# A change to a kernel

A Trainium2 kernel in raw Bass. Each change is traced through the code before it is run; then its result is given, and at the end why.

## The inputs

From the reference program:

~~~python
D_MODEL = 1024
BATCH = 1
SEQ = 256
DEPTH = 1
CHUNK = 64
D_RNN = 1024
RNN_BLOCKS = 16
RNN_BLOCK_DIM = D_RNN // RNN_BLOCKS
CONV_WIDTH = 4
LRU_C = 8.0
N_HEADS = 16
N_KV_HEADS = 4
HEAD_DIM = 64
D_ATTN = N_HEADS * HEAD_DIM
D_KV = N_KV_HEADS * HEAD_DIM
IDX_HEADS = 8
IDX_DIM = 64
TOPK_MAX = 256
D_FF = 4 * D_MODEL
N_BRANCHES = 2
EPS = 1e-6
SPLITS = (D_RNN, D_RNN, D_ATTN, D_KV, D_KV, IDX_HEADS * IDX_DIM, IDX_DIM, IDX_HEADS, N_BRANCHES * D_MODEL)
D_IN = D_RNN + D_RNN + D_ATTN + D_KV + D_KV + IDX_HEADS * IDX_DIM + IDX_DIM + IDX_HEADS + N_BRANCHES * D_MODEL
ATTN_HEADS = 4
QK_DIM = 64
V_DIM = 2 * QK_DIM
ATTN_WIDTH = ATTN_HEADS * V_DIM
ROPE_DIM = QK_DIM // 4
ROPE_THETA = 500000.0
Q_BLOCK = 128
HYENA_WIDTH = D_MODEL // 2
HYENA_ORDER = 2
FILTER_BANDS = 16
FILTER_EMB = 2 * FILTER_BANDS + 1
FILTER_HIDDEN = 64
DECAY_TARGET = 1e-2
FAST_DECAY_PCT = 0.3
SLOW_DECAY_PCT = 1.5
Q_COLS = ATTN_HEADS * 2 * QK_DIM
K_COLS = ATTN_HEADS * 2 * QK_DIM
def setup_inputs(seed=0):
    out = dict(first_inputs(seed))
    for name, value in second_inputs(seed + 1).items():
        if name != "x":
            out[name + "_2"] = value
    return out
def setup_inputs(seed=0):
    import zlib
    import numpy as np
    out = dict(_drawn_inputs(seed))
    spreads = {}
    factors = {'norm1_w': 2.788,
     'rg_ba': 8.0,
     'rg_bx': 8.0,
     'q_norm_w': 8.0,
     'k_norm_w': 8.0,
     'idx_k_norm_w': 3.891,
     'gate_b': 8.0,
     'norm2_w': 2.713,
     'norm1_g_2': 6.416,
     'short_conv_b_2': 8.0,
     'q_norm_g_2': 35.842,
     'k_norm_g_2': 42.098,
     'lambda_q1_2': 64.0,
     'lambda_k1_2': 32.542,
     'lambda_q2_2': 6.429,
     'lambda_k2_2': 200.0,
     'subln_g_2': 58.568,
     'filt_w1_2': 3.664,
     'filt_b1_2': 8.0,
     'filt_w2_2': 3.409,
     'filt_b2_2': 8.0,
     'filt_w3_2': 3.402,
     'filt_b3_2': 8.0,
     'filt_w_out_2': 3.257,
     'filt_freq_2': 8.0,
     'norm2_g_2': 23.841}
    for name, (base, spread) in spreads.items():
        noise = np.random.default_rng([zlib.crc32(name.encode()), seed]).standard_normal(out[name].shape)
        drawn = base * np.exp(spread * noise) if base else spread * noise
        out[name] = __import__('jax').numpy.asarray(drawn.astype(out[name].dtype))
    for name, factor in factors.items():
        out[name] = (out[name] * factor).astype(out[name].dtype)
    return out
~~~

## The kernel

This version passes the check below. Parts that the changes do not touch are left out, as marked.

~~~python
import math
from contextlib import ExitStack
import numpy as np
import concourse.bass as bass
from concourse import mybir
F32 = mybir.dt.float32
F32R = mybir.dt.float32r
ALU = mybir.AluOpType
ACT = mybir.ActivationFunctionType
AX = mybir.AxisListType
P = 128
T = 256
TT = T // P
D = 1024
KD = D // P
# ... lines 16 to 27 left out
UNIT = 4096
RING = 2
PIECE = 4
PIECES = 4
UNIT_PIECES = UNIT // (PIECE * P)
# ... lines 33 to 97 left out
def two_layers(nc, I, table, cols, out):
    with ExitStack() as ctx:
        sems = {}
        def S(name):
            if name not in sems:
                sems[name] = ctx.enter_context(nc.semaphore(name.replace(" ", "_")))
            return sems[name]
# ... lines 105 to 111 left out
        xT, hT = xh[:, 0:KD, :], xh[:, KD:2 * KD, :]
        with nc.sbuf_tensor("parts", [P, 8192], F32R) as parts:
            pass
        parts_room = sb("parts_room", [P, 8192])
        h_part = [parts[:, i * KD * T:(i + 1) * KD * T].rearrange("p (k t) -> p k t", k=KD) for i in range(2)]
        w_part = [parts[:, 4096 + i * 2048:6144 + i * 2048].rearrange("p (b k c) -> p b k c", b=PIECES, k=PIECE)
# ... lines 118 to 252 left out
        L2 = len(units)
# ... lines 254 to 258 left out
        MOE = len(units)
        MOE_UNITS = 3 * KD
        decay_end = cols["decay"][0] + cols["decay"][1]
        moe_room = [cst[:, decay_end - UNIT:decay_end], ring[:, (L2 + 10) % RING, :], ring[:, (L2 + 11) % RING, :],
                    area(19968, UNIT), xh.rearrange("p k t -> p (k t)"), parts_room[:, 0:UNIT],
                    parts_room[:, UNIT:2 * UNIT], area(0, UNIT)]
        MOE_RING = len(moe_room)
        loaded = [S(f"ring slot {s} loaded") for s in range(RING)]
        last_loaded = {L2 + 12 + i: S(f"last unit {i} loaded") for i in range(2)}
        moe_loaded = [S(f"expert ring slot {s} loaded") for s in range(MOE_RING)]
        def moe_slot(u):
            return moe_room[u % MOE_RING].rearrange("p (e c) -> p e c", e=GROUP)
        def slot_view(n, k):
            room = parts_room[:, (n - L2 - 12) * UNIT:(n - L2 - 11) * UNIT] if n in last_loaded else ring[:, n % RING, :]
            return room.rearrange("p (k c) -> p k c", k=k)
# ... lines 274 to 279 stand in the diff
            return ap.rearrange("(r c) -> r c", c=P)
        vec_loads = []
        for name, key in (("norm1", "norm1_w"), ("conv_b", "conv_b"), ("ba", "rg_ba"), ("bx", "rg_bx"), ("lam", "rg_lambda"),
                          ("norm2", "norm2_w"), ("norm1_2", "norm1_g_2"), ("norm2_2", "norm2_g_2"),
                          ("sconv_b", "short_conv_b_2")):
            vec_loads.append((name, rows(I[key][0])))
        for name, key in (("conv_w", "conv_w"), ("gate_b", "gate_b"), ("sconv_w", "short_conv_w_2")):
            vec_loads.append((name, I[key][0].rearrange("j (r c) -> (j r) c", c=P)))
        for name, key in (("qn", "q_norm_w"), ("kn", "k_norm_w"), ("ikn", "idx_k_norm_w"), ("qn2", "q_norm_g_2"),
                          ("kn2", "k_norm_g_2"), ("fb1", "filt_b1_2"), ("fb2", "filt_b2_2"), ("fb3", "filt_b3_2"),
                          ("freq", "filt_freq_2")):
            vec_loads.append((name, I[key]))
        vec_loads.append(("subln", I["subln_g_2"]))
        vec_loads = ([v for v in vec_loads if VEC[v[0]] < ROWS_A], [v for v in vec_loads if VEC[v[0]] >= ROWS_A])
        block = ctx.enter_context(nc.Block())
        use = [0] * 8
        bank_of, dense_at, used_at = {}, {}, {}
        seq = {"bank": 0, "dense": 0}
        def done(job):
            return S(dense_at[job][0]), dense_at[job][1]
        split_halves = [(n, h) for n in range(6, 12) for h in range(2)]
        LATE = len(split_halves)
        split_halves += [(n, h) for n in (14, 15, 16, 17) for h in range(2)]
        HALF_PIECES = 2 * KD // PIECE
        first_piece = {nh: HALF_PIECES * s for s, nh in enumerate(split_halves)}
# ... lines 305 to 311 stand in the diff
        def _(pe):
            def take(b, job):
                if use[b]:
                    pe.wait_ge(emptied[b], use[b])
                use[b] += 1
                bank_of[job] = (b, use[b])
                return bank[b]
            def wait_taken(job):
                b, n = bank_of[job]
                pe.wait_ge(emptied[b], n)
            def mm(o, l, r, first=True, last=True):
                return nc.tensor.matmul(o, lhsT=l, rhs=r, start=first, stop=last)
            def slot_ready(n):
                if n in last_loaded:
                    pe.wait_ge(last_loaded[n], 16)
                    return
                pe.wait_ge(loaded[n % RING], 16 * (n // RING + 1))
            def dense_bank(job):
                b = seq["bank"] % 4
                seq["bank"] += 1
                return take(b, job)
            def dense_done(ins, job):
                seq["dense"] += 1
                dense_at[job] = ("dense", seq["dense"])
                used_at[job[0]] = ("dense", seq["dense"])
                ins.then_inc(S("dense"), 1)
            def dense(n, h, src, nk=8):
                if h == 0:
                    slot_ready(n)
                w = slot_view(n, nk)
                ps = dense_bank((n, h))
                for t in range(2):
                    for k in range(nk):
                        c = (2 * h + t) * P
                        last = mm(ps[:, t * T:t * T + T], w[:, k, c:c + P], src[:, k, :], k == 0, k == nk - 1)
                dense_done(last, (n, h))
            def dense_split(n, h, h_set):
                ps = dense_bank((n, h))
                for t in range(2):
                    for q in range(KD // PIECE):
                        p = first_piece[(n, h)] + 2 * t + q
                        pe.wait_ge(S("pieces split"), p + 1)
                        for k in range(PIECE):
                            kk = PIECE * q + k
                            if t == 0:
                                pe.wait_ge(S("h split"), KD * h_set + kk + 1)
                            for m, (a, b) in enumerate(((0, 0), (0, 1), (1, 0))):
                                last = mm(ps[:, t * T:t * T + T], w_part[a][:, p % PIECES, k, :], h_part[b][:, kk, :],
# ... lines 360 to 365 stand in the diff
                ps = bank[bank_of[(n, h)][0]]
                o = ps[:, t * T:t * T + hi - lo] if hi - lo == T else ps[:, :]
                for k in range(KD):
                    last = mm(o, src[:, k, t * P:t * P + P], w[:, k, lo:hi], k == 0, k == KD - 1)
                return last
            def norm_stats(n):
                ps = take(5, ("stats", n))
                for k in range(KD):
                    pe.wait_ge(S("squares"), n * KD + k + 1)
                    last = mm(ps[:, 0:T], mean_d, hT[:, k, :], k == 0, k == KD - 1)
                last.then_inc(S("norm stats"), 1)
            def head_stats(i, n=512):
                ps = take(7, ("heads", i))
                pe.wait_ge(S("head squares"), i + 1)
                mm(ps[:, 0:n], mean_64, sqr[:, i % 2, 0:n]).then_inc(S("head stats"), 1)
            pe.wait_ge(S("tables loaded"), 16)
            pe.wait_ge(S("x loaded"), 16)
            for b in range(4):
                ps = take(4 + b, ("x", b))
                for k in (2 * b, 2 * b + 1):
                    for t in range(TT):
# ... lines 387 to 398 left out
            def filter_layer(l):
# ... lines 400 to 406 left out
                mm(ps[0:64, 0:T], w, src).then_inc(S("filter layer"), 1)
            norm_stats(0)
            pe.wait_ge(S("normed"), KD)
            dense(0, 0, hT)
            turn_vectors(1, ROWS_B)
            filter_layer(0)
            dense_bank((0, 1))
            for t in range(TT):
                last = token_major(0, 1, t, hT, 256, 512)
            dense_done(last, (0, 1))
            pe.wait_ge(S("indexer weights loaded"), 16)
            ps = take(4, "ik")
            for h in range(2):
                for k in range(KD):
                    last = mm(ps[64 * h:64 * h + 64, 0:T], ikiw[:, k, 0:64], hT[:, k, :], k == 0, k == KD - 1)
            last.then_inc(S("ik"), 1)
            ps = take(5, "iw")
            for t in range(TT):
                for k in range(KD):
                    last = mm(ps[:, 8 * t:8 * t + 8], hT[:, k, t * P:t * P + P], ikiw[:, k, 64:72], k == 0, k == KD - 1)
# ... lines 427 to 429 left out
            dense(1, 0, hT)
            head_stats(1, T)
            dense(1, 1, hT)
            filter_layer(2)
            def index_scores(a):
# ... lines 435 to 440 left out
                mm(ps[:, 0:2 * keys], iqT[:, t, q * P:q * P + P], ikpad[:, :, 0:keys]).then_inc(S("index scores"), 1)
            dense(2, 0, hT)
            for a in range(4):
                index_scores(a)
            dense(2, 1, hT)
# ... lines 446 to 448 left out
            dense(3, 0, hT)
            head_stats(3)
            dense(3, 1, hT)
            head_stats(4)
            dense(4, 0, hT)
            head_stats(5)
            dense(4, 1, hT)
            dense(5, 0, hT)
            dense(5, 1, hT)
            def att_scores(a):
# ... lines 459 to 462 left out
                for i in range(2):
                    ps = take(4 + i, ("att", a, i))
                    mm(ps[:, 0:2 * keys], qT[:, 2 * g + i, q * P:q * P + P], kpad[:, g, :, 0:keys])\
# ... lines 466 to 473 left out
            def att_out(a):
# ... lines 475 to 479 left out
                for h in range(2):
                    for kt in range(q + 1):
                        last = mm(ps[64 * h:64 * h + 64, 0:T], vtok[:, kt, g * 64:g * 64 + 64],
# ... lines 483 to 485 left out
            for a in range(8):
                att_scores(a)
                dense_split(*halves.pop(0), 0)
                att_turn(a)
                if a % 2:
                    dense_split(*halves.pop(0), 0)
                att_out(a)
            for k in range(KD):
# ... lines 494 to 497 left out
                mm(ps[:, 0:T], wa[:, k, :], xc[:, k, :])
                mm(ps[:, T:2 * T], wx[:, k, :], xc[:, k, :]).then_inc(S("rg"), 1)
            for a in range(8):
                wait_taken(("out", a))
            for n in (12, 13):
                for h in range(2):
                    dense(n, h, yatt)
            def filters(o):
                for jt in range(2):
                    for d in range(2):
                        ps = take(4 + 2 * jt + d, ("filter out", o, jt, d))
                        c = o * 1024 + d * 512
                        mm(ps[:, :], hid3[0:64, jt * P:jt * P + P], fwo[0:64, c:c + 512]).then_inc(S("filter out"), 1)
            def spectrum(o):
                pe.wait_ge(S("filter halves"), 2 * (o + 1))
                for m in range(5):
                    ps = take((4, 6, 7)[m % 3], ("spec", o, m))
                    src = fdif if m in (2, 3) else fsum
                    for jt in range(2):
                        if m < 4:
                            last = mm(ps[:, :], fwd[:, jt, m * P:m * P + P], src[:, o, jt, :], jt == 0, jt == 1)
                        else:
                            last = mm(ps[0:1, :], fwd[:, jt, T:T + 1], src[:, o, jt, :], jt == 0, jt == 1)
# ... lines 521 to 524 left out
            dense_split(14, 0, 1)
            dense_split(14, 1, 1)
            filters(1)
            dense_split(15, 0, 1)
            dense_split(15, 1, 1)
            pe.wait_ge(S("late tables loaded"), 16)
            spectrum(0)
            dense_split(16, 0, 2)
            dense_split(16, 1, 2)
            spectrum(1)
            dense_split(17, 0, 2)
            dense_split(17, 1, 2)
            norm_stats(1)
            ub = at["ff in"] = list(use)
            with pe.Fori(0, 4, 1) as i:
                for j in range(4):
                    pe.wait_ge(emptied[j], i + ub[j])
                    for t in range(2):
                        for q in range(KD // PIECE):
                            p = 4 * j + 2 * t + q
                            pe.wait_ge(S("pieces split"), i * 16 + (FF_PIECES + p + 1))
                            for k in range(PIECE):
                                kk = PIECE * q + k
                                if p < 2:
                                    pe.wait_ge(S("h split"), 3 * KD + kk + 1)
                                for m, (a, b) in enumerate(((0, 0), (0, 1), (1, 0))):
                                    last = mm(bank[j][:, t * T:t * T + T], w_part[a][:, p % PIECES, k, :], h_part[b][:, kk, :],
                                              kk == 0 and m == 0, kk == KD - 1 and m == 2)
                            last.then_inc(S("pieces used"), 1)
# ... lines 554 to 556 left out
            with pe.Fori(0, 4, 1) as i:
                for c in range(2):
                    pe.wait_ge(emptied[c], i + ub[c])
                    for q in range(UNIT_PIECES):
                        p = UNIT_PIECES * c + q
                        pe.wait_ge(S("pieces split"), i * 16 + (FF_PIECES + FF_IN_PIECES + p + 1))
                        pe.wait_ge(S("hidden split"), 2 * (q + 1))
                        for k in range(PIECE):
                            kk = PIECE * q + k
                            for m, (a, b) in enumerate(((0, 0), (0, 1), (1, 0))):
                                last = mm(bank[c][:, 0:T], w_part[a][:, p % PIECES, k, :], f_part[b][:, kk, :],
                                          kk == 0 and m == 0, kk == 31 and m == 2)
                        last.then_inc(S("pieces used"), 1)
            for b in range(2):
                use[b] += 4
            norm_stats(2)
# ... lines 573 to 579 stand in the diff
                mm(ps[:, :], C("perm"), rot).then_inc(S("rotated"), 1)
            def turn_hy(w):
                pe.wait_ge(S("short conv"), 4 * w + 4)
                for t in range(TT):
                    ps = take(4 + t, ("hy turn", w, t))
                    for k in range(4):
                        last = nc.tensor.transpose(ps[:, k * P:k * P + P], hyc[:, 4 * w + k, t * P:t * P + P], ident)
                    last.then_inc(S("hy turned"), 1)
            def to_freq(o, banks):
                for t in range(TT):
                    if o == 0:
                        wait_taken(("hy turn", 0, t))
                    else:
                        wait_taken(("hy time", 0, t))
                for m in range(2):
                    for part in range(2):
                        ps = take(banks[m][part], ("freq", o, m, part))
                        for t in range(TT):
                            c = part * T + m * P
                            last = mm(ps[:, :], fwd[:, t, c:c + P], ztok[:, t, :], t == 0, t == 1)
                        last.then_inc(S("freq"), 1)
            def to_time(o, banks):
                pe.wait_ge(S("products"), 2 * (o + 1))
                for t in range(2):
                    ps = take(banks[t], ("hy time", o, t))
                    if o == 0:
                        for m in range(4):
                            last = mm(ps[:, :], inv[:, m, t * P:t * P + P], ya[:, m, :], m == 0, m == 3)
                    else:
                        for c in range(2):
                            for m in range(4):
# ... lines 611 to 636 stand in the diff
                pe.wait_ge(S("heads roped"), 4)
                ps = take(4, ("att2", a))
                mm(ps[:, :], q2[:, h, q * P:q * P + P], kpad2[:, h, :, :]).then_inc(S("att2 scores"), 1)
            def att2_turn(a):
                pe.wait_ge(S("probs2"), a + 1)
                ps = take(5, ("turn2", a))
                for kt in range(TT):
                    last = nc.tensor.transpose(ps[:, kt * P:kt * P + P], prob2[:, 0, kt * P:kt * P + P], ident)
                last.then_inc(S("probs2 turned"), 1)
            def att2_out(h):
                wait_taken(("turn2", 2 * h + 1))
                for t in range(TT):
                    wait_taken((L2 + 5, t))
                ps = dense_bank(("out2", h))
                for kt in range(TT):
                    last = mm(ps[:, 0:T], v2[:, kt, h * P:h * P + P], aT[:, kt, :], kt == 0, kt == 1)
                last.then_inc(S("att2 out"), 1)
            def sub_stats(h):
                pe.wait_ge(S("out2 squares"), h + 1)
                ps = dense_bank(("sub", h))
                mm(ps[:, 0:T], mean_128, sqr[:, 0, 0:T]).then_inc(S("sub stats"), 1)
            halves = [(n, h) for n in range(L2 + 6, L2 + 10) for h in range(2)]
            for a in range(8):
                att2_scores(a)
                dense_split(*halves[a], 4)
# ... lines 662 to 671 left out
            for h in range(4):
                dense(L2 + 10, h, hyo, 4)
            for h in range(4):
                wait_taken(("out2", h))
            for h in range(4):
                dense(L2 + 11, h, att, 4)
            for t in range(TT):
# ... lines 679 to 691 left out
            def logits(t):
                for i in range(2):
                    wait_taken(("un", t, i))
                for k in range(KD):
                    last = mm(bank[4][:, t * EXPERTS:(t + 1) * EXPERTS], h2T[:, k, t * P:t * P + P], router[:, k, :],
                              k == 0, k == KD - 1)
                return last
            slot_ready(L2 + 12)
            slot_ready(L2 + 13)
            for t in range(TT):
                for n in (L2 + 12, L2 + 13):
                    if (t, n) == (1, L2 + 13):
                        turn_un(0)
                    dense_bank((n, t))
                    dense_done(token_major(n, t, t, merged2, 0, 512), (n, t))
# ... lines 707 to 714 left out
            for t in range(TT):
# ... lines 716 to 719 left out
            for t in range(TT):
# ... lines 721 to 723 left out
            def gather(g):
                for b in (6, 7):
# ... lines 726 to 730 left out
                    for k in range(4):
                        for t in range(TT):
                            kk = 4 * (b - 6) + k
                            last = mm(bank[b][:, k * P:k * P + P], un[:, t, kk * P:kk * P + P], pick[:, t, at_g],
# ... lines 735 to 739 left out
            for g in range(GROUPS):
                ps = take(4 + g % 2, ("spread", g))
                for t in range(TT):
# ... lines 743 to 745 left out
            base = seq["dense"]
            at["moe"] = (base, ug)
            with pe.Fori(0, GROUPS, 1) as g:
# ... lines 749 to 754 left out
                for k in range(KD):
                    for m in range(2):
                        w = moe_slot(2 * k + m)
                        unit_ready(2 * k + m)
                        for h in range(2):
                            for e in range(GROUP):
                                last = mm(bank[2 * m + h][CAP * e:CAP * e + CAP, :], xg[:, k, CAP * e:CAP * e + CAP],
                                          w[:, e, 512 * h:512 * h + 512], k == 0, k == KD - 1)
                            last.then_inc(S("dense"), 1)
# ... lines 764 to 773 left out
                for k in range(KD):
                    w = moe_slot(2 * KD + k)
                    unit_ready(2 * KD + k)
                    for h in range(2):
                        for e in range(GROUP):
                            last = mm(bank[4 + h][CAP * e:CAP * e + CAP, :], hhT[:, k, CAP * e:CAP * e + CAP],
                                      w[:, e, 512 * h:512 * h + 512], k == 0, k == KD - 1)
                        last.then_inc(S("dense"), 1)
                pe.wait_ge(S("spread copied"), g + 1)
                for h in range(2):
                    pe.wait_ge(emptied[4 + h], g * 2 + (ug[4 + h] + 2))
                    for t in range(TT):
                        b = 2 * h + t
                        pe.wait_ge(emptied[b], g * 2 + (ug[b] + 1))
                        mm(bank[b][:, :], spread[:, t * P:t * P + P], eo[:, 512 * h:512 * h + 512])\
# ... lines 789 to 797 left out
        def _(sp):
# ... lines 799 to 806 left out
            def slot_used(n):
                if FF_IN <= n < L2:
                    return "pieces split", FF_PIECES + UNIT_PIECES * (n - FF_IN + 1)
                return used_at[n]
            for n in range(MOE):
                if n >= RING:
                    counter, count = dense_at[(L2 + 9, 1)] if n in last_loaded else slot_used(n - RING)
                    sp.wait_ge(S(counter), count)
                sp.dma_start(slot_view(n, units[n].shape[1]), units[n])\
# ... lines 816 to 822 left out
                if n == 3:
# ... lines 824 to 826 left out
                    for v, key in enumerate(("lambda_q1_2", "lambda_k1_2", "lambda_q2_2", "lambda_k2_2")):
# ... lines 828 to 830 left out
            free = [("hy time", 4),
                    used_at[L2 + 10], used_at[L2 + 11],
                    ("merged2", 4),
                    ("x2 turned", 4),
                    used_at[L2 + 12], used_at[L2 + 13],
                    used_at[L2 + 13]]
            with sp.Fori(0, GROUPS, 1) as g:
                for u in range(MOE_UNITS):
# ... lines 839 to 842 left out
                    sp.wait_ge(S("dense"), g * (2 * MOE_UNITS) + (base + 2 * (u - MOE_RING) + 2))
                    sp.dma_start(moe_slot(u), src).then_inc(moe_loaded[u % MOE_RING], 16)
            for h in range(2):
                for t in range(TT):
# ... lines 847 to 852 left out
        def _(act):
# ... lines 854 to 871 left out
            def squares(n, ahead=None):
                for k in range(KD):
# ... lines 874 to 881 left out
                    A(hT[:, k, :], xT[:, k, :], ACT.Square).then_inc(S("squares"), 1)
# ... lines 883 to 922 left out
            def round_piece(i, p, first, start):
                n = first + p // UNIT_PIECES
                if p % UNIT_PIECES == 0 or (isinstance(i, int) and p % HALF_PIECES == 0):
                    act.wait_ge(loaded[n % RING], i * 16 + 16 * (n // RING + 1))
                if start + p >= PIECES:
                    act.wait_ge(S("pieces used"), i * 16 + (start + p - PIECES + 1))
                A(w_part[0][:, p % PIECES], piece_of(n, p), ACT.Copy).then_inc(S("pieces rounded"), 1)
            def round_half(s):
                n, h = split_halves[s]
                for p in range(HALF_PIECES * h, HALF_PIECES * (h + 1)):
                    round_piece(0, p, n, first_piece[(n, 0)])
            def round_next(pieces, first, start):
                for p in range(pieces):
                    round_piece(0, p, first, start)
            def round_h(src, counter, counts):
                for k in range(KD):
                    act.wait_ge(S(counter), counts[k])
                    A(h_part[0][:, k, :], src[:, k, :], ACT.Copy).then_inc(S("h rounded"), 1)
# ... lines 941 to 955 left out
            round_h(hT, "normed", [k + 1 for k in range(KD)])
# ... lines 957 to 984 left out
            round_half(0)
            half(5, 1)
            halves = [(n, h) for n in range(6, 12) for h in range(2)]
            ahead = iter(range(1, LATE))
            for a in range(8):
# ... lines 990 to 995 left out
                round_half(next(ahead))
# ... lines 997 to 1001 left out
                if a % 2:
                    if a < 7:
                        round_half(next(ahead))
# ... lines 1005 to 1041 left out
            round_half(LATE + 0)
            round_h(gate, "y rnn", [1 + k // 4 for k in range(KD)])
            for s in range(1, 5):
                round_half(LATE + s)
            round_h(merged, "merged", [1 + k // 2 for k in range(KD)])
            take_spectrum(0)
            round_half(LATE + 5)
            round_half(LATE + 6)
            take_spectrum(1)
            round_half(LATE + 7)
            squares(1, lambda: round_next(PIECES, FF_IN, FF_PIECES))
            root_of(("stats", 1), T, "norm stats", 2)
            round_h(hT, "normed", [KD + k + 1 for k in range(KD)])
            act.wait_ge(S("lambda dots"), 2)
            A(lam[:, 2:4], lam[:, 0:2], ACT.Exp).then_inc(S("lambda exp"), 1)
            def ff_bank(i, j, to):
                for p in range(4 * j + PIECES, min(4 * j + 4 + PIECES, to)):
                    round_piece(i, p, FF_IN, FF_PIECES)
                if to == 16 and j == 3:
                    round_next(PIECES, FF_OUT, FF_PIECES + FF_IN_PIECES)
                act.wait_ge(S("pieces used"), i * 16 + (FF_PIECES + 4 * j + 4))
# ... lines 1063 to 1071 left out
            with act.Fori(0, 3, 1) as i:
                for p in range(PIECES, PIECES + 16):
                    round_piece(i, p, FF_OUT, FF_PIECES + FF_IN_PIECES)
            for p in range(PIECES, 16):
                round_piece(3, p, FF_OUT, FF_PIECES + FF_IN_PIECES)
            squares(2, lambda: round_half(LATE + 8))
            root_of(("stats", 2), T, "norm stats", 3)
            round_h(hT, "normed", [2 * KD + k + 1 for k in range(KD)])
            def hy_half(j):
                n, h = L2 + j // 2, j % 2
                act.wait_ge(*done((n, h)))
                act.wait_ge(S("pads set again"), 2)
                empty(A(hyraw[:, 2 * j:2 * j + 2, 1:T + 1], pair(ps((n, h))[:, :]), ACT.Copy), (n, h))
                wait_taken((n, h))
                for k in (2 * j, 2 * j + 1):
                    A(hyc[:, k, :], hyraw[:, k, 0:T], ACT.Identity, scale=V("sconv_w", k), bias=V("sconv_b", k))\
                        .then_inc(S("short tap"), 1)
            def qk_half(i):
                n, h = L2 + 3 + i // 2, i % 2
                act.wait_ge(*done((n, h)))
# ... lines 1092 to 1114 stand in the diff
                for m in range(2):
                    ins = A(prob2[:, m, :], ps(("att2", a))[:, m * T:m * T + T], ACT.Exp, bias=nmx[:, m:m + 1],
                            scale=SC1, accum_out=rsum[:, m:m + 1])
# ... lines 1118 to 1124 stand in the diff
                act.wait_ge(S("probs2 turned"), a + 1)
                if q == 0 and h:
                    act.wait_ge(S("att2 out"), h)
                empty(A(aT[:, :, q * P:q * P + P], pair(ps(("turn2", a))[:, 0:T]), ACT.Copy), ("turn2", a))
                if q:
                    act.wait_ge(S("att2 out"), h + 1)
                    act.wait_ge(S("head stats"), 10)
                    if h:
                        act.wait_ge(S("sub stats"), h)
                    A(sqr[:, 0, 0:T], ps(("out2", h))[:, 0:T], ACT.Square).then_inc(S("out2 squares"), 1)
                    root_of(("sub", h), T, "sub stats", h + 1)
            for n, gates in ((L2 + 8, gates_h), (L2 + 6, gates_d)):
                for j in range(4):
                    wait_taken((n + j // 2, j % 2))
                A(gates, gates, ACT.Sigmoid).then_inc(S("gates opened"), 1)
            for t in range(TT):
                for n in range(2):
                    wait_taken((L2 + 12 + n, t))
# ... lines 1143 to 1149 left out
            for t in range(TT):
# ... lines 1151 to 1165 left out
            with act.Fori(0, GROUPS, 1) as g:
                act.wait_ge(S("dense"), g * (2 * MOE_UNITS) + (base + 4 * KD))
# ... lines 1168 to 1173 left out
                act.wait_ge(S("dense"), g * (2 * MOE_UNITS) + (base + 2 * MOE_UNITS))
# ... lines 1175 to 1177 left out
        def _(dve):
# ... lines 1179 to 1220 left out
            def norm(n, name):
                invert(T, ("stats", n))
                for k in range(KD):
                    X.scalar_tensor_tensor(hT[:, k, :], xT[:, k, :], V(name, k), rstd[:, 0:T], ALU.mult, ALU.mult)\
                        .then_inc(S("normed"), 1)
# ... lines 1226 to 1241 left out
            def rest_of_piece(i, p, first, start):
                n = first + p // UNIT_PIECES
                dve.wait_ge(S("pieces rounded"), i * 16 + (start + p + 1))
                X.tensor_tensor(w_part[1][:, p % PIECES], piece_of(n, p), w_part[0][:, p % PIECES].bitcast(F32),
                                ALU.subtract).then_inc(S("pieces split"), 1)
            def rest_of_half(s):
                n, h = split_halves[s]
                for p in range(HALF_PIECES * h, HALF_PIECES * (h + 1)):
                    rest_of_piece(0, p, n, first_piece[(n, 0)])
            def rest_of_next(pieces, first, start):
                for p in range(pieces):
                    rest_of_piece(0, p, first, start)
            def rest_of_h(src, h_set, k):
                dve.wait_ge(S("h rounded"), KD * h_set + k + 1)
                X.tensor_tensor(h_part[1][:, k, :], src[:, k, :], h_part[0][:, k, :].bitcast(F32), ALU.subtract)\
                    .then_inc(S("h split"), 1)
# ... lines 1258 to 1270 left out
            for h in range(2):
                sl = slice(64 * h, 64 * h + 64)
                ins = X.scalar_tensor_tensor(ikpad[sl, h, :], ps("ik")[sl, 0:T], V("ikn")[sl], rstd[sl, 0:T],
# ... lines 1274 to 1276 left out
            for k in range(KD):
                rest_of_h(hT, 0, k)
            def index_sum(a):
# ... lines 1280 to 1282 left out
                for i in range(2):
                    w = iw[:, 8 * q + 2 * t + i:8 * q + 2 * t + i + 1]
                    src = far if t == 0 and i == 0 else score
                    ins = X.scalar_tensor_tensor(score[:, q, 0:keys], relu[:, a % 2, i * keys:(i + 1) * keys], w,
# ... lines 1287 to 1317 left out
            rest_of_half(0)
            ahead = iter(range(1, LATE))
            for a in range(8):
# ... lines 1321 to 1339 left out
                rest_of_half(next(ahead))
                if q:
# ... lines 1342 to 1344 left out
                    if a < 7:
                        rest_of_half(next(ahead))
# ... lines 1347 to 1349 left out
                for j in range(1, 4):
                    ins = X.scalar_tensor_tensor(xc[:, a, :], rnn[:, a, 1 + j:1 + j + T], V("conv_w", 8 * j + a),
# ... lines 1352 to 1355 left out
            def split_norm(n, name, h_set):
                invert(T, ("stats", n))
                for k in range(KD + 1):
                    if k < KD:
                        X.scalar_tensor_tensor(hT[:, k, :], xT[:, k, :], V(name, k), rstd[:, 0:T], ALU.mult, ALU.mult)\
                            .then_inc(S("normed"), 1)
                    if k:
                        rest_of_h(hT, h_set, k - 1)
# ... lines 1364 to 1404 left out
            rest_of_half(LATE + 0)
# ... lines 1406 to 1409 left out
            for j in range(4):
                filter_window(j // 2, j % 2)
                rest_of_half(LATE + j + 1)
# ... lines 1413 to 1422 left out
            for j in range(4):
                if j < 3:
                    rest_of_half(LATE + 5 + j)
                else:
                    rest_of_next(PIECES, FF_IN, FF_PIECES)
# ... lines 1428 to 1437 left out
            def ff_bank(i, j, to):
                for p in range(4 * j + PIECES, min(4 * j + 4 + PIECES, to)):
                    rest_of_piece(i, p, FF_IN, FF_PIECES)
                if to == 16 and j == 3:
                    rest_of_next(PIECES, FF_OUT, FF_PIECES + FF_IN_PIECES)
# ... lines 1443 to 1447 left out
                X.tensor_tensor(f_part[1][:, bass.ds(i * 8 + 2 * j, 2), :], pair(fsq[:, j % 2, :]),
                                f_part[0][:, bass.ds(i * 8 + 2 * j, 2), :].bitcast(F32), ALU.subtract)\
                    .then_inc(S("hidden split"), 1)
# ... lines 1451 to 1455 left out
            def ff_out_tile(i, c, to):
                for p in range(8 * c + PIECES, min(8 * c + 8 + PIECES, to)):
                    rest_of_piece(i, p, FF_OUT, FF_PIECES + FF_IN_PIECES)
                if to == 16 and c == 1:
                    rest_of_half(LATE + 8)
                dve.wait_ge(S("pieces used"), i * 16 + (FF_PIECES + FF_IN_PIECES + 8 * c + 8))
                xk = xT[:, bass.ds(i * 2 + c, 1), :]
                X.tensor_tensor(xk, bank[c][:, 0:T].unsqueeze(1), xk, ALU.add).then_inc(emptied[c], 1)
            with dve.Fori(0, 3, 1) as i:
                for c in range(2):
                    ff_out_tile(i, c, 32)
            for c in range(2):
                ff_out_tile(3, c, 16)
            split_norm(2, "norm1_2", 4)
            dve.wait_ge(S("lambda exp"), 2)
            link(X.tensor_tensor(lam[:, 4:5], lam[:, 3:4], lam[:, 2:3], ALU.subtract))
# ... lines 1472 to 1478 stand in the diff
                                            ALU.mult, ALU.add))
                X.scalar_tensor_tensor(hyc[:, k, :], hyraw[:, k, 2:T + 2], V("sconv_w", 24 + k), hyc[:, k, :],
                                       ALU.mult, ALU.add).then_inc(S("short conv"), 1)
            def head_norm(i):
                n, h = L2 + 3 + i // 2, i % 2
                invert(512, ("heads", 6 + i))
                X.scalar_tensor_tensor(rot, ps((n, h))[:, :], V("qn2" if i < 2 else "kn2"), rstd[:, :],
                                       ALU.mult, ALU.mult).then_inc(emptied[bank_of[(n, h)][0]], 1)
                wait_taken((n, h))
                link(X.tensor_tensor(pair(rot2), pair(rot), C("cos").unsqueeze(1).broadcast_to([P, 2, T]), ALU.mult))
            def finish_rope(i):
                dve.wait_ge(S("rotated"), i + 1)
                empty(X.tensor_tensor(pair(rot), pair(ps(("rope", i))[:, :]), C("sin").unsqueeze(1).broadcast_to([P, 2, T]),
                                      ALU.mult), ("rope", i))
                wait_taken(("rope", i))
                if i < 2:
                    X.tensor_tensor(q2[:, 2 * i:2 * i + 2, :], pair(rot), pair(rot2), ALU.add).then_inc(S("heads roped"), 1)
                else:
                    for side in range(2):
                        sl = slice(64 * side, 64 * side + 64)
                        ins = X.tensor_tensor(kpad2[sl, 2 * (i - 2):2 * (i - 2) + 2, side, :], pair(rot[sl]), pair(rot2[sl]),
# ... lines 1500 to 1502 left out
            def multiply(o):
                for m in range(2):
                    zc, zs = ps(("freq", o, m, 0)), ps(("freq", o, m, 1))
                    pc, pz = spec[:, o, m, :], spec[:, o, 2 + m, :]
                    dve.wait_ge(S("freq"), 4 * o + 2 * m + 2)
                    X.tensor_tensor(ya[:, m, :], zc[:, :], pc, ALU.mult)
                    empty(X.tensor_tensor(ya[:, 2 + m, :], zc[:, :], pz, ALU.mult), ("freq", o, m, 0))
                    X.tensor_tensor(cross[:, 0, :], zs[:, :], pz, ALU.mult)
                    empty(X.tensor_tensor(cross[:, 1, :], zs[:, :], pc, ALU.mult), ("freq", o, m, 1))
                    wait_taken(("freq", o, m, 0))
                    wait_taken(("freq", o, m, 1))
                    minus = row0[:, 1:2] if m == 0 else -1.0
                    link(X.scalar_tensor_tensor(ya[:, m, :], cross[:, 0, :], minus, ya[:, m, :], ALU.mult, ALU.add))
                    link(X.tensor_tensor(ya[:, 2 + m, :], ya[:, 2 + m, :], cross[:, 1, :], ALU.add))
                    if m == 0:
                        X.tensor_copy(ya[0:1, 2, :], cross[0:1, 0, :]).then_inc(S("products"), 1)
# ... lines 1519 to 1537 stand in the diff
                empty(X.tensor_tensor(ztok[:, t, :], ps(("hy time", 0, t))[:, :], g1tok[:, t, :], ALU.mult), ("hy time", 0, t))
            def normalise2(a):
                h, q = a // 2, a % 2
                dve.wait_ge(S("att2 scores"), a + 1)
                link(X.tensor_reduce(mx[:, 0:2], pair(ps(("att2", a))[:, :]), AX.X, ALU.max))
                X.tensor_scalar(nmx[:, 0:2], mx[:, 0:2], -SC1, None, ALU.mult).then_inc(S("maxima2"), 1)
                wait_taken(("att2", a))
                link(X.reciprocal(rsum[:, 0:2], rsum[:, 0:2]))
                link(X.tensor_tensor(rsum[:, 1:2], rsum[:, 1:2], lam[:, 4:5], ALU.mult))
# ... lines 1547 to 1560 stand in the diff
                    for t in range(2):
                        dve.wait_ge(S("hy time"), 3 + t)
                        empty(X.tensor_tensor(hyo[:, 2 * t:2 * t + 2, :], pair(ps(("hy time", 1, t))[:, :]),
                                              hyo[:, 2 * t:2 * t + 2, :], ALU.mult), ("hy time", 1, t))
                if q:
                    invert(T, ("sub", h))
                    empty(X.scalar_tensor_tensor(att[:, h, :], ps(("out2", h))[:, 0:T], lam[:, 5:6], rstd[:, 0:T],
                                                 ALU.mult, ALU.mult), ("out2", h))
            dve.wait_ge(S("gates opened"), 1)
            for h in range(4):
                n = L2 + 10
                dve.wait_ge(*done((n, h)))
                empty(X.tensor_tensor(merged2[:, 2 * h:2 * h + 2, :], pair(ps((n, h))[:, :]), gates_h[:, 2 * h:2 * h + 2, :],
                                      ALU.mult), (n, h))
            dve.wait_ge(S("gates opened"), 2)
            for h in range(4):
                n = L2 + 11
# ... lines 1578 to 1583 left out
            for t in range(TT):
# ... lines 1585 to 1587 left out
            def add_mixers(t, n):
                dve.wait_ge(*done((L2 + 12 + n, t)))
                wait_taken(("x2", t, n))
                xx = x2[:, t, 512 * n:512 * n + 512]
                empty(X.tensor_tensor(xx, ps((L2 + 12 + n, t))[:, :], xx, ALU.add), (L2 + 12 + n, t))
# ... lines 1593 to 1615 left out
            for t in range(TT):
# ... lines 1617 to 1635 left out
            for t in range(TT):
# ... lines 1637 to 1639 left out
            for t in range(TT):
# ... lines 1641 to 1652 left out
            with dve.Fori(0, GROUPS, 1) as g:
# ... lines 1654 to 1661 left out
                dve.wait_ge(S("dense"), g * (2 * MOE_UNITS) + (base + 2 * MOE_UNITS))
                X.tensor_copy(eo[:, 512:1024], bank[5][:, :]).then_inc(emptied[5], 1)
                for h in range(2):
                    for t in range(TT):
# ... lines 1666 to 1670 left out
        def _(pool):
# ... lines 1672 to 1689 left out
            pool.wait_ge(S("pieces used"), L2_PIECES)
# ... lines 1691 to 1711 left out
~~~

## The check

Each version is built for the chip and then run in the instruction-level simulator with its race detector on. The run must end, and the outputs must be finite and agree with the reference within bounds. A version can fail by a data race, a semaphore race, a deadlock, NaN or inf, wrong values, a read of memory that it has not written, or a refusal by the build. The simulator fills memory that was never written with NaN and refuses most reads of bytes that still belong to an earlier tile. The race detector takes semaphore waits and drains, with what follows from them, as order. Queue order serves between TensorE's matmuls and transposes, except in the row-tile case below; on another engine it does not order a compute instruction's write after an earlier compute instruction's read, whatever the distance. It also counts as data races, when nothing orders them, two engines on one PSUM bank and 32-partition quadrant, reads included; two matmuls from different row tiles of one tiling mode into one bank and quadrant; and two Pool instructions in which different Q7 cores both read or both write the same 16 partitions, the cores being counted from each operand's start partition. A wait on an engine's compute instruction covers its earlier compute instructions. Most reads of SBUF or PSUM bytes last written under another tensor's name are refused, padding included.

## Change 1, to the kernel above

~~~diff
--- before.py
+++ after.py
@@ -274,6 +274,8 @@
         def piece_of(n, p):
             if FF_OUT <= n < L2:
                 return slot_view(n, 32)[:, PIECE * (p % UNIT_PIECES):PIECE * (p % UNIT_PIECES) + PIECE, :]
+            if n == L2 + 5:
+                return slot_view(n, 8)[:, p % UNIT_PIECES, :].rearrange("p (k c) -> p k c", c=P)
             t, q = (p % UNIT_PIECES) // 2, p % 2
             return slot_view(n, 8)[:, PIECE * q:PIECE * q + PIECE, t * P:t * P + P]
         def rows(ap):
@@ -305,7 +307,7 @@
         FF_PIECES = HALF_PIECES * len(split_halves)
         FF_IN_PIECES = 8 * UNIT_PIECES
         L2_PIECES = FF_PIECES + 2 * FF_IN_PIECES
-        for s, nh in enumerate([(L2 + n, h) for n in (0, 1, 2, 6, 7, 8, 9) for h in range(2)]):
+        for s, nh in enumerate([(L2 + n, h) for n in range(10) for h in range(2)]):
             first_piece[nh] = L2_PIECES + HALF_PIECES * s
             split_halves.append(nh)
         @block.tensor
@@ -360,6 +362,23 @@
                                           kk == 0 and m == 0, kk == KD - 1 and m == 2)
                         last.then_inc(S("pieces used"), 1)
                 dense_at[(n, h)] = ("pieces used", p + 1)
+                used_at[n] = ("pieces split", p + 1)
+            def token_split(n, h_set, between):
+                pss = [dense_bank((n, t)) for t in range(TT)]
+                for k in range(KD):
+                    p = first_piece[(n, 0)] + k
+                    pe.wait_ge(S("pieces split"), p + 1)
+                    pe.wait_ge(S("h split"), KD * h_set + k + 1)
+                    for t in range(TT):
+                        for m, (a, b) in enumerate(((0, 0), (0, 1), (1, 0))):
+                            last = mm(pss[t][:, :], h_part[a][:, k, t * P:t * P + P],
+                                      w_part[b][:, p % PIECES].rearrange("p k c -> p (k c)"),
+                                      k == 0 and m == 0, k == KD - 1 and m == 2)
+                    last.then_inc(S("pieces used"), 1)
+                    if k == 3:
+                        between()
+                for t in range(TT):
+                    dense_at[(n, t)] = ("pieces used", p + 1)
                 used_at[n] = ("pieces split", p + 1)
             def token_major(n, h, t, src, lo, hi):
                 w = slot_view(n, 8)
@@ -573,7 +592,6 @@
             for n in range(L2, L2 + 3):
                 for h in range(2):
                     dense_split(n, h, 4)
-            pe.wait_ge(S("normed"), 3 * KD)
             def rope(i):
                 wait_taken((L2 + 3 + i // 2, i % 2))
                 ps = take(7, ("rope", i))
@@ -611,26 +629,21 @@
                                 cc = (2 * t + c) * P
                                 last = mm(ps[:, c * T:c * T + T], ya[:, m, cc:cc + P], inv[:, m, :], m == 0, m == 3)
                     last.then_inc(S("hy time"), 1)
-            dense(L2 + 3, 0, hT)
+            dense_split(L2 + 3, 0, 4)
             head_stats(6)
             turn_hy(0)
-            dense(L2 + 3, 1, hT)
+            dense_split(L2 + 3, 1, 4)
             rope(0)
             head_stats(7)
             turn_hy(1)
-            dense(L2 + 4, 0, hT)
+            dense_split(L2 + 4, 0, 4)
             rope(1)
             head_stats(8)
             to_freq(0, ((4, 5), (4, 5)))
-            dense(L2 + 4, 1, hT)
+            dense_split(L2 + 4, 1, 4)
             rope(2)
             head_stats(9)
-            slot_ready(L2 + 5)
-            for t in range(TT):
-                dense_bank((L2 + 5, t))
-                dense_done(token_major(L2 + 5, t, t, hT, 0, 512), (L2 + 5, t))
-                if t == 0:
-                    rope(3)
+            token_split(L2 + 5, 4, lambda: rope(3))
             to_time(0, (5, 6))
             def att2_scores(a):
                 h, q = a // 2, a % 2
@@ -1092,23 +1105,27 @@
                 head_square(6 + i, ps((n, h))[:, :])
                 root_of(("heads", 6 + i), 512, "head stats", 7 + i)
             for j in range(6):
-                if j < 5:
-                    round_half(LATE + 9 + j)
+                round_half(LATE + 9 + j)
                 hy_half(j)
+            round_half(LATE + 15)
             qk_half(0)
             for t in range(TT):
                 act.wait_ge(S("hy turned"), t + 1)
                 empty(A(ztok[:, t, :], ps(("hy turn", 0, t))[:, :], ACT.Copy), ("hy turn", 0, t))
+            round_half(LATE + 16)
             qk_half(1)
             for t in range(TT):
                 act.wait_ge(S("hy turned"), 2 + t + 1)
                 empty(A(g1tok[:, t, :], ps(("hy turn", 1, t))[:, :], ACT.Copy), ("hy turn", 1, t))
+            round_half(LATE + 17)
             qk_half(2)
+            round_half(LATE + 18)
             qk_half(3)
+            round_half(LATE + 19)
+            round_half(LATE + 20)
             for t in range(TT):
                 act.wait_ge(*done((L2 + 5, t)))
                 empty(A(v2[:, t, :], ps((L2 + 5, t))[:, :], ACT.Copy), (L2 + 5, t))
-            round_half(LATE + 14)
             for a in range(8):
                 h, q = a // 2, a % 2
                 act.wait_ge(S("maxima2"), a + 1)
@@ -1118,7 +1135,7 @@
                 empty(ins, ("att2", a))
                 n, hh_ = L2 + 6 + a // 2, a % 2
                 if a < 7:
-                    round_half(LATE + 15 + a)
+                    round_half(LATE + 21 + a)
                 act.wait_ge(*done((n, hh_)))
                 dst = (gates_d if a < 4 else gates_h)[:, 2 * (a % 4):2 * (a % 4) + 2, :]
                 empty(A(dst, pair(ps((n, hh_))[:, :]), ACT.Copy), (n, hh_))
@@ -1472,7 +1489,7 @@
             link(X.tensor_scalar(lam[:, 4:5], lam[:, 4:5], -0.2, None, ALU.add))
             link(X.tensor_scalar(lam[:, 5:6], V("subln"), 0.8, None, ALU.mult))
             for k in range(12):
-                if k % 2 == 0 and k < 10:
+                if k % 2 == 0:
                     rest_of_half(LATE + 9 + k // 2)
                 dve.wait_ge(S("short tap"), k + 1)
                 link(X.scalar_tensor_tensor(hyc[:, k, :], hyraw[:, k, 1:T + 1], V("sconv_w", 12 + k), hyc[:, k, :],
@@ -1519,19 +1536,25 @@
                     else:
                         X.tensor_copy(cross[:, 1, 0:8], cross[:, 0, 0:8]).then_inc(S("products"), 1)
                     dve.wait_ge(S("products"), 2 * o + m + 1)
+            rest_of_half(LATE + 15)
             head_norm(0)
             dve.wait_ge(S("pads set again"), 2)
+            rest_of_half(LATE + 16)
             finish_rope(0)
             head_norm(1)
+            rest_of_half(LATE + 17)
             finish_rope(1)
             head_norm(2)
             for o in range(2):
                 for m in range(5):
                     wait_taken(("spec", o, m))
+            rest_of_half(LATE + 18)
             multiply(0)
             finish_rope(2)
             head_norm(3)
+            rest_of_half(LATE + 19)
             finish_rope(3)
+            rest_of_half(LATE + 20)
             for t in range(TT):
                 dve.wait_ge(S("hy time"), t + 1)
                 wait_taken(("hy turn", 1, t))
@@ -1547,14 +1570,13 @@
                 link(X.tensor_scalar(prob2[:, 1, :], prob2[:, 1, :], rsum[:, 1:2], None, ALU.mult))
                 X.scalar_tensor_tensor(prob2[:, 0, :], prob2[:, 0, :], rsum[:, 0:1], prob2[:, 1, :], ALU.mult, ALU.add)\
                     .then_inc(S("probs2"), 1)
-            rest_of_half(LATE + 14)
             for a in range(8):
                 h, q = a // 2, a % 2
                 if a:
                     dve.wait_ge(S("probs2 turned"), a)
                 normalise2(a)
                 if a < 7:
-                    rest_of_half(LATE + 15 + a)
+                    rest_of_half(LATE + 21 + a)
                 if a == 1:
                     multiply(1)
                 if a == 3:
~~~

### Trace

1. The diff, hunk by hunk.
 - `piece_of`: for n = L2+5, a piece is one row k of the [8, 512] slot, viewed as [P, 4, 128].
 - `first_piece` list: 10 units instead of 7, so 20 late halves instead of 14.
 - New `token_split`: two dense banks, `h_part` stationary, `w_part` moving; increments "pieces used"; calls `between()` after k = 3.
 - Removal of `pe.wait_ge(S("normed"), 3 * KD)`.
 - PE: L2+3 and L2+4 go through `dense_split`, L2+5 through `token_split` with `rope(3)` inside.
 - ACT: `round_half` LATE+9..14 in the j loop, LATE+15..20 spread through the q/k part, LATE+21+a in attention.
 - DVE: the matching `rest_of_half` calls, with LATE+18 before `multiply(0)`.

2. Numbering. HALF_PIECES = 2·8/4 = 4 and UNIT_PIECES = 4096/512 = 8. `split_halves` holds 12 + 8 = 20 entries before the new list, so LATE = 12 and LATE+8 = index 20 = (L2, 0). Hence LATE+14 = (L2+3, 0), +15 = (L2+3, 1), +16 = (L2+4, 0), +17 = (L2+4, 1), +18 = (L2+5, 0), +19 = (L2+5, 1), +20 = (L2+6, 0), +27 = (L2+9, 1). FF_PIECES = 80 and L2_PIECES = 80 + 128 = 208. First pieces: (L2+3, 0) 232, (L2+3, 1) 236, (L2+4, 0) 240, (L2+4, 1) 244, (L2+5, 0) 248, (L2+5, 1) 252. Attention consumes (L2+6, 0) to (L2+9, 1), rounded as LATE+20 and LATE+21..27; the indices agree.

3. `piece_of` and `token_split` shapes. `slot_view(n, 8)[:, p % 8, :]` is [P, 512], split into [P, 4, 128], matching `w_part[0][:, p % PIECES]`. In `token_split` the last two dims merge to 512 contiguous columns, one PSUM bank of 2 KiB. The stationary operand is [128, 128] of `h_part`, the moving one [128, 512]. Both come from the F32R `parts`, and the output bank is PSUM, so the operands are legal. Each row k is one contraction block, matching `h_part[..][:, k, ..]`.

4. Does the removed "normed" wait leave a PE read of hT uncovered? The L2+3..5 matmuls now read `h_part`. `dense_split` and `token_split` wait on "h split" up to 4·8 + kk + 1, and DVE increments that after its subtract. The removed wait is no longer needed here.

5. Ring of four pieces. `round_piece` waits `pieces used >= start + p - PIECES + 1`, so piece p may be rounded only once piece p − 4 has been multiplied. Each half therefore waits on the PE work of the half before it. `rest_of_piece` on DVE waits "pieces rounded". So `rest_of_half(LATE+s)` blocks DVE until PE has run half s − 1. The placement in the DVE stream must be tested against what PE needs from DVE.

6. First trips, LATE+14 and LATE+15. DVE splits LATE+14 at k = 10; PE runs `dense_split(L2+3, 0)` (pieces 232..235). ACT then rounds LATE+15, and DVE splits it before `head_norm(0)`. PE's `head_stats(6)` needs ACT's `qk_half(0)`, which follows that round; `turn_hy(0)` needs only "short conv" and its banks. PE reaches `dense_split(L2+3, 1)`. Nothing here blocks.

7. Middle trips, LATE+16 and LATE+17. Rounding 16 needs pieces 236..239, used in `dense_split(L2+3, 1)`. That job precedes `rope(0)` on PE, so DVE's `rest_of_half(LATE+16)` completes, then `finish_rope(0)` frees bank 7 for `head_stats(7)`. ACT's `qk_half(1)` feeds it; `turn_hy(1)` and `dense_split(L2+4, 0)` use 240..243. LATE+17 is then rounded and split, and `finish_rope(1)` frees bank 7 for `head_stats(8)`. These trips go through.

8. LATE+18. PE order from here:
 `head_stats(8)`, `to_freq(0, ((4, 5), (4, 5)))`, `dense_split(L2 + 4, 1, 4)`.
 In `to_freq`, m = 0 takes banks 4 and 5; m = 1 takes 4 again, and `take` does `pe.wait_ge(emptied[b], use[b])`. The previous job on bank 4 is ("freq", 0, 0, 0). Who empties it? Only `multiply(0)`: `empty(X.tensor_tensor(ya[:, 2 + m, :], zc[:, :], pz, ALU.mult), ("freq", o, m, 0))`.

9. DVE order at that point: `head_norm(2)`, the waits on ("spec", o, m), `rest_of_half(LATE + 18)`, `multiply(0)`. `rest_of_half(LATE+18)` first waits "pieces rounded" ≥ 248 + 0 + 1 = 249. ACT's rounding of piece 248 waits "pieces used" ≥ 248 − 4 + 1 = 245. Completed PE work before `dense_split(L2+4, 1)` leaves that semaphore at 244 (pieces 0..243). Piece 244 is the first of `dense_split(L2+4, 1)`, which stands after `to_freq(0)` on PE.

10. Can anything else break the circle? PE waits at m = 1 of `to_freq` for emptied[4]; DVE supplies it only in `multiply(0)`; DVE waits for ACT to round 248; ACT waits for PE's piece 244. Only PE's `dense_split` or `token_split` raise "pieces used" in this part, and none can run ahead in the PE stream. Each engine issues its waits in program order, so no schedule avoids it. Before the change DVE went from the spec waits straight to `multiply(0)`.

11. Remaining places. `rope(3)` inside `token_split` after k = 3 needs `head_norm(3)`, which precedes `rest_of_half(LATE+19)` on DVE, so it would not block by itself. Its bank 7 is not one of the two dense banks. LATE+20 after `finish_rope(3)` needs the last pieces of L2+5, after `rope(3)` on PE; no cycle there. The SP ring waits use `used_at[n]` = ("pieces split", p + 1), which the new function sets with `first_piece[(n, 0)] + 7 + 1`, covering both raw-slot readers, since the DVE split follows the ACT round of the same piece.

12. Weighing. Shapes, indices, operand types and the removed wait hold in the printed lines. The placement of `rest_of_half(LATE + 18)` ahead of `multiply(0)` closes a cycle among PE, DVE and ACT on every schedule, and nothing found earlier in the run fails before it. The forecast is a hang with PE in `to_freq(0)`, DVE at "pieces rounded" 249 and ACT at "pieces used" 245.

Verdict before the run: it deadlocks (chance of passing: 3 in 100).

### Result

The version deadlocked.

~~~text
DeadlockException: Deadlock detected!
simulate(): machine quiescent with 35 timeline(s) still parked — deadlock:
  core 0 I-3104: parked on SemWait { wait: SyncWait { sync_type: semaphore, id: 104, ant_name: Some("bank4_emptied"), wait_mode: sem_ge_imm, wait_value: Some(31), wait_reg: None }, receive_overhead_ns: 29 }
  core 0 I-4523: parked on SemWait { wait: SyncWait { sync_type: semaphore, id: 143, ant_name: Some("pieces_split"), wait_mode: sem_ge_imm, wait_value: Some(256), wait_reg: None }, receive_overhead_ns: 0 }
  core 0 I-5768: parked on SemWait { wait: SyncWait { sync_type: semaphore, id: 145, ant_name: Some("pieces_used"), wait_mode: sem_ge_imm, wait_value: Some(245), wait_reg: None }, receive_overhead_ns: 8 }
[cut]
~~~

## Trying a fix

Steps 8 to 10 found it: `bank4_emptied` 31 is PE's second take of bank 4 in `to_freq(0)`, and `pieces_used` 245 is ACT's round of piece 248. The printed part cuts DVE's wait; `pieces_split` 256 is SP's, for `used_at[L2 + 5]`. `multiply(0)` must precede the half.

~~~diff
--- before.py
+++ after.py
@@ -1549,6 +1549,6 @@
                 for m in range(5):
                     wait_taken(("spec", o, m))
+            multiply(0)
             rest_of_half(LATE + 18)
-            multiply(0)
             finish_rope(2)
             head_norm(3)
~~~

`multiply(0)` frees banks 4 and 5, so PE ends `to_freq(0)` and multiplies pieces 244 to 247, already split. ACT then rounds 248 to 251, and DVE splits them before `finish_rope(2)`. `head_stats(9)` follows, and `token_split` reaches `rope(3)` with `head_norm(3)` done. Piece numbers and buffers stay the same. The remaining risk is a race or a wait in left-out lines that relied on the old dense jobs. Chance of passing: 85 in 100.

The patched version passed the check.

The pass confirms that the swap removes the hang, and that no second fault stood behind it in the simulator's run; the patched version was not run on a chip. It cures the fault, adds no wait and keeps every line of the change. It gives up only having (L2+5, 0) split before the products of `multiply(0)`. The printed code shows no other place with the same slip.

## Why change 1 failed

The rule comes from the code: each queue meets its waits in order, so a split inserted ahead of work that PE needs, before it can use earlier pieces, closes a circle. Before the change, DVE went straight from the spec waits to `multiply(0)`, and nothing there waited on the ring of pieces. A chip would hang too (not run); the Trainium skill's hang page lists unsatisfiable semaphore waits as a cause.

The trace in hindsight. The forecast of a deadlock was right, and steps 8 to 10 decided it. The counts recompute: LATE = 12, L2_PIECES = 208, 248 as the first piece of (L2+5, 0) and 256 as the end of unit L2+5. Step 7 is loose in one phrase: `turn_hy(1)` only transposes `hyc` and uses no pieces, so 240..243 are used by `dense_split(L2 + 4, 0, 4)` alone.

The printed part of the message does not show step 12's DVE wait at 249; it follows from the code. The count 31 for bank 4 rests on takes in left-out lines and cannot be recounted here; ACT's wait for 245 shows that PE has not finished piece 244, and in the printed code the second take in `to_freq(0)` is the wait on bank 4 before it that stays unmet. The patched version bears out, on the simulator, step 4 (the removed "normed" wait) and step 11 (`rope(3)` inside `token_split`, and the splits of LATE+19 and LATE+20), since it keeps all of them.

To carry over. When splitting work through a small ring is inserted into an engine's stream, compute which consumer step must free the ring slot, then check that nothing the consumer needs first, such as a PSUM bank being emptied, stands behind the inserted call on that same engine or waits, through another engine, for something that does.
